# A change to a kernel

A Trainium2 kernel in Tile. Each change is traced through the code before it is run; then its result is given, and at the end why.

## The reference

~~~python
import math
import jax, jax.numpy as jnp
from jax import lax
import numpy as np
D_MODEL = 2048
BATCH = 1
SEQ = 512
DEPTH = 1
CHUNK = 64
Q_BLOCK = 128
EPS = 1e-6
SB_HEADS = 8
SB_HEAD_DIM = 128
SB_WIDTH = SB_HEADS * SB_HEAD_DIM
MLA_HEADS = 8
MLA_NOPE_DIM = 128
MLA_ROPE_DIM = 64
MLA_QK_DIM = MLA_NOPE_DIM + MLA_ROPE_DIM
MLA_V_DIM = 128
MLA_WIDTH = MLA_HEADS * MLA_V_DIM
Q_LORA_RANK = 512
KV_LORA_RANK = 256
ROPE_THETA = 10000.0
D_MIX = SB_WIDTH + MLA_WIDTH
IN_SPLITS = (SB_WIDTH, SB_WIDTH, SB_WIDTH, SB_WIDTH,
             Q_LORA_RANK, KV_LORA_RANK, MLA_ROPE_DIM, MLA_WIDTH)
D_IN = sum(IN_SPLITS)
kernel_name = 'hybrid_stickbreak_mla_block'
def rms_norm(x, w):
    xf = x.astype(jnp.float32)
    y = xf * lax.rsqrt(jnp.mean(xf * xf, axis=-1, keepdims=True) + EPS)
    return (y * w.astype(jnp.float32)).astype(x.dtype)
def rope_tables(positions):
    inv_freq = ROPE_THETA ** (-jnp.arange(0, MLA_ROPE_DIM, 2, dtype=jnp.float32) / MLA_ROPE_DIM)
    ang = positions.astype(jnp.float32)[..., None] * inv_freq
    return jnp.cos(ang), jnp.sin(ang)
def apply_rope(x, cos, sin):
    x1, x2 = jnp.split(x.astype(jnp.float32), 2, axis=-1)
    out = jnp.concatenate([x1 * cos - x2 * sin, x2 * cos + x1 * sin], axis=-1)
    return out.astype(x.dtype)
def to_heads(t, n_heads):
    b, s, _ = t.shape
    return t.reshape(b, s, n_heads, -1).transpose(0, 2, 1, 3)
def from_heads(t):
    b, h, s, d = t.shape
    return t.transpose(0, 2, 1, 3).reshape(b, s, h * d)
def stick_breaking_attention(q, k, v):
    seq, d = q.shape[2], q.shape[3]
    scale = 1.0 / math.sqrt(d)
    outs = []
    for b0 in range(0, seq, Q_BLOCK):
        kl = b0 + Q_BLOCK
        z = jnp.einsum('bhqd,bhkd->bhqk', q[:, :, b0:kl], k[:, :, :kl]).astype(jnp.float32) * scale
        t_idx = b0 + jnp.arange(Q_BLOCK)[:, None]
        s_idx = jnp.arange(kl)[None, :]
        before = s_idx < t_idx
        log_keep = jnp.where(before, jax.nn.log_sigmoid(-z), 0.0)
        later = lax.cumsum(log_keep, axis=3, reverse=True) - log_keep
        a = jnp.where(before, jnp.exp(jax.nn.log_sigmoid(z) + later), 0.0)
        outs.append(jnp.einsum('bhqk,bhkd->bhqd', a.astype(v.dtype), v[:, :, :kl]))
    return jnp.concatenate(outs, axis=2)
def chunk_causal_softmax_attention(q, k, v):
    seq, d = q.shape[2], q.shape[3]
    scale = 1.0 / math.sqrt(d)
    outs = []
    for b0 in range(0, seq, Q_BLOCK):
        kl = b0 + Q_BLOCK
        s_ = jnp.einsum('bhqd,bhkd->bhqk', q[:, :, b0:kl], k[:, :, :kl]).astype(jnp.float32) * scale
        t_chunk = (b0 + jnp.arange(Q_BLOCK))[:, None] // CHUNK
        s_chunk = jnp.arange(kl)[None, :] // CHUNK
        s_ = jnp.where(s_chunk <= t_chunk, s_, -jnp.inf)
        p = jax.nn.softmax(s_, axis=-1)
        outs.append(jnp.einsum('bhqk,bhkd->bhqd', p.astype(v.dtype), v[:, :, :kl]))
    return jnp.concatenate(outs, axis=2)
def hybrid_layer(x, cos, sin, pre_norm_w, w_in, q_norm_w, w_q_up, kv_norm_w, w_kv_up, w_out, post_norm_w):
    b, s, _ = x.shape
    h = rms_norm(x, pre_norm_w)
    proj = h @ w_in
    split_pts = tuple(int(i) for i in np.cumsum(IN_SPLITS)[:-1])
    sb_q, sb_k, sb_v, sb_gate, c_q, c_kv, k_rope, mla_gate = jnp.split(proj, split_pts, axis=-1)
    o_a = from_heads(stick_breaking_attention(to_heads(sb_q, SB_HEADS),
                                              to_heads(sb_k, SB_HEADS),
                                              to_heads(sb_v, SB_HEADS)))
    q_full = (rms_norm(c_q, q_norm_w) @ w_q_up).reshape(b, s, MLA_HEADS, MLA_QK_DIM)
    q_nope, q_rot = jnp.split(q_full, [MLA_NOPE_DIM], axis=-1)
    q_rot = apply_rope(q_rot, cos[:, :, None, :], sin[:, :, None, :])
    kv = (rms_norm(c_kv, kv_norm_w) @ w_kv_up).reshape(b, s, MLA_HEADS, MLA_NOPE_DIM + MLA_V_DIM)
    k_nope, v_mla = jnp.split(kv, [MLA_NOPE_DIM], axis=-1)
    k_rot = apply_rope(k_rope, cos, sin)
    k_rot = jnp.broadcast_to(k_rot[:, :, None, :], (b, s, MLA_HEADS, MLA_ROPE_DIM))
    q_mla = jnp.concatenate([q_nope, q_rot], axis=-1).transpose(0, 2, 1, 3)
    k_mla = jnp.concatenate([k_nope, k_rot], axis=-1).transpose(0, 2, 1, 3)
    o_b = from_heads(chunk_causal_softmax_attention(q_mla, k_mla, v_mla.transpose(0, 2, 1, 3)))
    mixed = jnp.concatenate([o_a * jax.nn.silu(sb_gate), o_b * jax.nn.silu(mla_gate)], axis=-1)
    y = mixed @ w_out
    return x + rms_norm(y, post_norm_w)
def setup_inputs(seed: int = 0) -> dict:
    key = jax.random.key(seed)
    ks = jax.random.split(key, 12)
    f32 = jnp.float32
    x = jax.random.normal(ks[0], (BATCH, SEQ, D_MODEL), f32)
    positions = jnp.broadcast_to(jnp.arange(SEQ, dtype=jnp.int32)[None, :], (BATCH, SEQ))
    pre_norm_w = 1.0 + 0.05 * jax.random.normal(ks[1], (DEPTH, D_MODEL), f32)
    w_in = jax.random.normal(ks[2], (DEPTH, D_MODEL, D_IN), f32) * D_MODEL ** -0.5
    q_norm_w = 1.0 + 0.05 * jax.random.normal(ks[3], (DEPTH, Q_LORA_RANK), f32)
    w_q_up = jax.random.normal(ks[4], (DEPTH, Q_LORA_RANK, MLA_HEADS * MLA_QK_DIM), f32) * Q_LORA_RANK ** -0.5
    kv_norm_w = 1.0 + 0.05 * jax.random.normal(ks[5], (DEPTH, KV_LORA_RANK), f32)
    w_kv_up = jax.random.normal(ks[6], (DEPTH, KV_LORA_RANK, MLA_HEADS * (MLA_NOPE_DIM + MLA_V_DIM)), f32) * KV_LORA_RANK ** -0.5
    w_out = jax.random.normal(ks[7], (DEPTH, D_MIX, D_MODEL), f32) * D_MIX ** -0.5
    post_norm_w = 1.0 + 0.05 * jax.random.normal(ks[8], (DEPTH, D_MODEL), f32)
    return {'x': x, 'positions': positions, 'pre_norm_w': pre_norm_w, 'w_in': w_in,
            'q_norm_w': q_norm_w, 'w_q_up': w_q_up, 'kv_norm_w': kv_norm_w, 'w_kv_up': w_kv_up,
            'w_out': w_out, 'post_norm_w': post_norm_w}
def reference(x, positions, pre_norm_w, w_in, q_norm_w, w_q_up, kv_norm_w, w_kv_up, w_out, post_norm_w):
    cos, sin = rope_tables(positions)
    for i in range(DEPTH):
        x = hybrid_layer(x, cos, sin, pre_norm_w[i], w_in[i], q_norm_w[i], w_q_up[i],
                         kv_norm_w[i], w_kv_up[i], w_out[i], post_norm_w[i])
    return x
_drawn_inputs = setup_inputs
def setup_inputs(seed=0):
    import zlib
    import numpy as np
    out = dict(_drawn_inputs(seed))
    spreads = {}
    factors = {'q_norm_w': 8.0, 'kv_norm_w': 5.421}
    for name, (base, spread) in spreads.items():
        noise = np.random.default_rng([zlib.crc32(name.encode()), seed]).standard_normal(out[name].shape)
        drawn = base * np.exp(spread * noise) if base else spread * noise
        out[name] = __import__('jax').numpy.asarray(drawn.astype(out[name].dtype))
    for name, factor in factors.items():
        out[name] = (out[name] * factor).astype(out[name].dtype)
    return out
~~~

## The kernel

This version passes the check below.

~~~python
import math
from contextlib import ExitStack
import numpy as np
import concourse.bass as bass
import concourse.tile as tile
from concourse import mybir
from concourse._compat import with_exitstack
F32 = mybir.dt.float32
F32R = mybir.dt.float32r
BF16 = mybir.dt.bfloat16
I32 = mybir.dt.int32
AF = mybir.ActivationFunctionType
ALU = mybir.AluOpType
AX = mybir.AxisListType
PSUM = bass.MemoryType.PSUM
P = 128
S = 512
D = 2048
NK = D // P
NB = S // P
H = 8
EPS = 1e-6
NEG = -1.0e30
SB_SCALE = 1.0 / math.sqrt(128.0)
MLA_SCALE = 1.0 / math.sqrt(192.0)
MAGIC = 12582912.0
TWO_PI = 2.0 * math.pi
SIN_MAX = 3.1415925
SLOTS = {"g": 48, "q4": 4, "row": 6, "tr": 4, "t": 4, "gt": 2, "mv": 4, "qrt": 8}
N_RAW = 4
N_WARM = 10
N_HI = 3
def _bits(v, n):
    m, e = math.frexp(v)
    return math.ldexp(float(round(math.ldexp(m, n))), e - n)
def _parts(v, widths):
    out = []
    for n in widths:
        c = _bits(v, n)
        out.append(c)
        v -= c
    out.append(v)
    return out
@with_exitstack
def block(ctx: ExitStack, tc: tile.TileContext, a: dict):
    nc = tc.nc
    act, dve, pool, pe = nc.scalar, nc.vector, nc.gpsimd, nc.tensor
    const = ctx.enter_context(tc.tile_pool(name="const", bufs=1))
    gen = ctx.enter_context(tc.tile_pool(name="gen", bufs=1))
    dram = ctx.enter_context(tc.tile_pool(name="dram", bufs=1, space=bass.MemoryType.DRAM))
    ring = ctx.enter_context(tc.tile_pool(name="ring", bufs=N_RAW))
    tiny = ctx.enter_context(tc.tile_pool(name="tiny", bufs=16))
    psum = ctx.enter_context(tc.tile_pool(name="psum", bufs=4, space=PSUM))
    def g(name, dt=F32, tag="g"):
        return gen.tile([P, S], dt, tag=tag, name=name, bufs=SLOTS[tag])
    def bank(name, dt=F32):
        return psum.tile([P, S], dt, tag="ps", name=name, bufs=4)
    def zbank(name, dt=F32):
        return psum.tile([P, S], dt, tag="z", name=name, bufs=2)
    def tbank(name, dt=F32):
        return psum.tile([P, S], dt, tag="t", name=name, bufs=2)
    def sm(name):
        return g(name, tag="row")[:, :P]
    def tn(name, n=1):
        return tiny.tile([P, n], F32, tag="tiny", name=name)
    def load(out, in_):
        tc.keep_in_program_order(nc.sync.dma_start(out=out, in_=in_))
    def tokens(t, b):
        return t[:, b * P:(b + 1) * P]
    def split(hi, lo, src, scale=None, pin=False):
        if scale is None:
            i = act.copy(out=hi, in_=src)
            j = dve.tensor_tensor(out=lo, in0=src, in1=hi.bitcast(F32), op=ALU.subtract)
            if pin:
                tc.keep_in_program_order(i)
                tc.keep_in_program_order(j)
        else:
            act.activation(out=hi, in_=src, func=AF.Copy, scale=scale)
            dve.scalar_tensor_tensor(out=lo, in0=src, scalar=scale, in1=hi.bitcast(F32), op0=ALU.mult, op1=ALU.subtract)
    def weights(src, n):
        raw = ring.tile([P, 1024], F32, tag="raw", name="raw", bufs=N_RAW)
        load(out=raw[:, :n], in_=src)
        hi = ring.tile([P, 1024], F32R, tag="whi", name="whi", bufs=N_HI)
        lo = ring.tile([P, 1024], F32R, tag="wlo", name="wlo", bufs=N_HI)
        split(hi[:, :n], lo[:, :n], raw[:, :n])
        return hi, lo
    def small_weights(src, n, pin=False):
        raw = ring.tile([P, 768], F32, tag="mraw", name="mraw", bufs=1)
        pool.dma_start(out=raw[:, :n], in_=src)
        hi = ring.tile([P, 768], F32R, tag="mhi", name="mhi", bufs=1)
        lo = ring.tile([P, 768], F32R, tag="mlo", name="mlo", bufs=1)
        split(hi[:, :n], lo[:, :n], raw[:, :n], pin=pin)
        return hi, lo
    def mm(out, lhsT, rhs, start, stop, **kw):
        tc.keep_in_program_order(pe.matmul(out=out, lhsT=lhsT, rhs=rhs, start=start, stop=stop, **kw))
    def transpose(out, in_, identity):
        tc.keep_in_program_order(pe.transpose(out, in_, identity))
    def mm3(out, sth, stl, mvh, mvl, first, last, **kw):
        mm(out, sth, mvh, first, False, **kw)
        mm(out, sth, mvl, False, False, **kw)
        mm(out, stl, mvh, False, last, **kw)
    pre_w = const.tile([P, NK], F32, name="pre_w")
    nc.scalar.dma_start(out=pre_w, in_=a["pre_w"])
    mhalf = const.tile([P, NB], F32, name="mhalf")
    pool.memset(mhalf, -0.5)
    zero = const.tile([P, 1], F32, name="zero")
    pool.memset(zero, 0.0)
    warm = tn("warm")
    act.activation(out=warm, in_=zero, func=AF.Square)
    ones = const.tile([P, P], F32, name="ones")
    pool.memset(ones, 1.0)
    ident = const.tile([P, P], F32, name="ident")
    pool.affine_select(out=ident, in_=ones, compare_op=ALU.is_equal, fill=0.0, base=0, pattern=[[-1, P]], channel_multiplier=1)
    ident_r = const.tile([P, P], F32R, name="ident_r")
    zeros = sm("zeros")
    pool.memset(zeros, 0.0)
    m_sb = const.tile([P, P], F32, name="m_sb")
    pool.affine_select(out=m_sb, in_=zeros, compare_op=ALU.is_gt, fill=NEG, base=0, pattern=[[-1, P]], channel_multiplier=1)
    rstd_bc = const.tile([P, S], F32, name="rstd_bc")
    def rms_factor(name, ss, n, cols):
        m = tn(name + "_m", cols)
        dve.tensor_scalar(out=m, in0=ss, scalar1=1.0 / n, scalar2=EPS, op0=ALU.mult, op1=ALU.add)
        r = const.tile([P, cols], F32, name=name)
        pool.tensor_tensor(out=r, in0=m, in1=mhalf[:, :cols], op=ALU.pow)
        return r
    idle = g("idle", BF16)
    dve.memset(idle, 0.0)
    wb = zbank("warm_ps")
    for _ in range(N_WARM):
        mm(wb, idle[:, :P], idle, True, True)
    hh, hl = [], []
    ssx = const.tile([P, NB, 4], F32, name="ssx")
    x_pieces = [(b, i) for b in range(NB) for i in range(4)]
    def load_h(k, cuts=(slice(0, S),)):
        xk = g(f"xt{k}")
        hi, lo = g(f"hh{k}", F32R), g(f"hl{k}", F32R)
        hh.append(hi)
        hl.append(lo)
        for c in cuts:
            load(out=xk[:, c], in_=a["xt"][k][:, c])
            split(hi[:, c], lo[:, c], xk[:, c], scale=pre_w[:, k:k + 1])
            yield
    def square_x(n):
        for b, i in x_pieces[:n]:
            xx = g(f"xs{b}_{i}")
            load(out=xx, in_=a["x"][b * P:(b + 1) * P, i * S:(i + 1) * S])
            act.activation(out=xx, in_=xx, func=AF.Square, accum_out=ssx[:, b, i:i + 1])
        del x_pieces[:n]
    def group_proj(src, width, banks, first=False):
        cuts = [(0, 1), (1, 2)] if first else [(0, 2)]
        cuts += [(k, k + 2) for k in range(2, NK, 2)]
        for k0, k1 in cuts:
            parts = []
            if first:
                parts = [load_h(k, (slice(0, 256), slice(256, S)) if k == 0 else (slice(0, S),)) for k in range(k0, k1)]
                for p_ in parts:
                    next(p_)
            i, o = k0 // 2, (k0 % 2) * width
            wh, wl = weights(src[i, :, o:o + (k1 - k0) * width], (k1 - k0) * width)
            for p_ in parts:
                next(p_, None)
            for k in range(k0, k1):
                c = slice((k - k0) * width, (k - k0 + 1) * width)
                if first and k == 0:
                    for st, mv in ((hh, wh), (hl, wh), (hh, wl)):
                        for b in range(NB):
                            mm(banks[b][:, :width], tokens(st[k], b), mv[:, c], st is hh and mv is wh, False)
                    continue
                for b in range(NB):
                    mm3(banks[b][:, :width], tokens(hh[k], b), tokens(hl[k], b), wh[:, c], wl[:, c], k == 0, k == NK - 1)
                    yield
            if first and k0 >= 4:
                square_x(3)
    def column_proj(t, out):
        for half in range(2):
            wh, wl = weights(a["w_t"][t, half], 1024)
            for j in range(8):
                k = half * 8 + j
                c = slice(j * P, (j + 1) * P)
                mm3(out, wh[:, c], wl[:, c], hh[k], hl[k], k == 0, k == NK - 1)
                yield
    cq_banks = [zbank("cq") for _ in range(2)] + [tbank("cq") for _ in range(2)]
    for _ in group_proj(a["w_cq"], 512, cq_banks, first=True):
        pass
    pos_i = tiny.tile([P, NB], I32, tag="tinyi", name="pos_i", bufs=1)
    pool.dma_start(out=pos_i, in_=a["pos"])
    pos = tn("pos", NB)
    tc.keep_in_program_order(dve.tensor_copy(out=pos, in_=pos_i))
    freq = sm("freq")[:, :32]
    pool.dma_start(out=freq, in_=a["freq"])
    ang = sm("ang")
    for b in range(NB):
        tc.keep_in_program_order(dve.tensor_scalar(out=ang[:, b * 32:(b + 1) * 32], in0=freq, scalar1=pos[:, b:b + 1], scalar2=None, op0=ALU.mult))
    def rounded(src, scale, name):
        t = sm(name)
        dve.tensor_scalar(out=t, in0=src, scalar1=scale, scalar2=MAGIC, op0=ALU.mult, op1=ALU.add)
        dve.tensor_scalar(out=t, in0=t, scalar1=-MAGIC, scalar2=None, op0=ALU.add)
        return t
    def fma(out, x, c, y):
        dve.scalar_tensor_tensor(out=out, in0=x, scalar=c, in1=y, op0=ALU.mult, op1=ALU.add)
    def turns(n, unit, name):
        c1, c2, c3 = _parts(math.fmod(unit / TWO_PI, 1.0), (12, 12))
        t = sm(name)
        dve.tensor_scalar(out=t, in0=n, scalar1=c1, scalar2=None, op0=ALU.mult)
        w = rounded(t, 1.0, name + "w")
        dve.tensor_tensor(out=t, in0=t, in1=w, op=ALU.subtract)
        fma(t, n, c2, t)
        fma(t, n, c3, t)
        return t
    def reduced(r, name):
        w = rounded(r, 1.0 / TWO_PI, name)
        for p_ in _parts(TWO_PI, (12, 12)):
            fma(r, w, -p_, r)
    big = rounded(ang, 2.0 ** -20, "big")
    fma(ang, big, -2.0 ** 20, ang)
    f1 = turns(big, 2.0 ** 20, "f1")
    mid = rounded(ang, 2.0 ** -8, "mid")
    fma(ang, mid, -2.0 ** 8, ang)
    f2 = turns(mid, 2.0 ** 8, "f2")
    dve.tensor_tensor(out=f1, in0=f1, in1=f2, op=ALU.add)
    reduced(ang, "w1")
    fma(ang, f1, TWO_PI, ang)
    reduced(ang, "w2")
    dve.tensor_scalar(out=ang, in0=ang, scalar1=SIN_MAX, scalar2=-SIN_MAX, op0=ALU.min, op1=ALU.max)
    sin = sm("sin")
    tc.keep_in_program_order(act.activation(out=sin, in_=ang, func=AF.Sin))
    neg = sm("neg")
    dve.tensor_scalar(out=neg, in0=ang, scalar1=-1.0, scalar2=None, op0=ALU.mult)
    dve.tensor_tensor(out=ang, in0=ang, in1=neg, op=ALU.max)
    dve.tensor_scalar(out=ang, in0=ang, scalar1=-1.0, scalar2=math.pi / 2, op0=ALU.mult, op1=ALU.add)
    cos = sm("cos")
    act.activation(out=cos, in_=ang, func=AF.Sin)
    tabs = {}
    for nm, s in (("k", 1.0), ("q", MLA_SCALE)):
        ct = const.tile([P, NB, 2, 32], F32, name="cos_" + nm)
        st = const.tile([P, NB, 2, 32], F32, name="sin_" + nm)
        cv, sv = cos.rearrange("p (b f) -> p b f", b=NB), sin.rearrange("p (b f) -> p b f", b=NB)
        for half in range(2):
            dve.tensor_scalar(out=ct[:, :, half, :], in0=cv, scalar1=s, scalar2=None, op0=ALU.mult)
            dve.tensor_scalar(out=st[:, :, half, :], in0=sv, scalar1=s if half else -s, scalar2=None, op0=ALU.mult)
        tabs[nm] = (ct, st)
    ss = const.tile([P, NB], F32, name="ss")
    dve.tensor_reduce(out=ss, in_=ssx, axis=AX.X, op=ALU.add)
    rstd = rms_factor("rstd", ss, D, NB)
    rq_pos = const.tile([P, NB], F32, name="rq_pos")
    dve.tensor_scalar(out=rq_pos, in0=rstd, scalar1=SB_SCALE, scalar2=None, op0=ALU.mult)
    rq_neg = const.tile([P, NB], F32, name="rq_neg")
    dve.tensor_scalar(out=rq_neg, in0=rstd, scalar1=-SB_SCALE, scalar2=None, op0=ALU.mult)
    dve.tensor_copy(out=ident_r, in_=ident)
    q_w = const.tile([P, 4], F32, name="q_w")
    pool.dma_start(out=q_w, in_=a["q_w"])
    kv_w = const.tile([P, 2], F32, name="kv_w")
    pool.dma_start(out=kv_w, in_=a["kv_w"])
    def latent(banks, n, width, name):
        ssl = const.tile([P, NB], F32, name=name + "ss")
        cs = []
        for b in range(NB):
            c = g(f"{name}{b}")
            dve.tensor_scalar(out=c[:, :width], in0=banks[b][:, :width], scalar1=rstd[:, b:b + 1], scalar2=None, op0=ALU.mult)
            junk = g("junk", tag="tr")
            act.activation(out=junk[:, :n], in_=c[:, :n], func=AF.Square, accum_out=ssl[:, b:b + 1])
            cs.append(c)
        return cs, ssl
    def latent_scale(cs, r, n):
        for b in range(NB):
            dve.tensor_scalar(out=cs[b][:, :n], in0=cs[b][:, :n], scalar1=r[:, b:b + 1], scalar2=None, op0=ALU.mult)
    def latent_t(cs, c, new_bank, w, name):
        tp = new_bank("tpc")
        for b in range(NB):
            transpose(tokens(tp, b), cs[b][:, c * P:(c + 1) * P], ident)
        hi, lo = g(f"{name}h{c}", F32R), g(f"{name}l{c}", F32R)
        split(hi, lo, tp, scale=w[:, c:c + 1])
        return hi, lo
    done = {}
    def gate(t, name):
        ps = bank("gps")
        yield from column_proj(t, ps)
        gr = g(name, tag="gt")
        dve.tensor_tensor(out=gr, in0=ps, in1=rstd_bc, op=ALU.mult)
        sg = g("sg", tag="tr")
        act.activation(out=sg, in_=gr, func=AF.Sigmoid)
        dve.tensor_tensor(out=gr, in0=gr, in1=sg, op=ALU.mult)
        return gr
    def sb_values(grp):
        banks = [bank(f"v{grp}_{b}") for b in range(NB)]
        yield from group_proj(a["w_v"][grp], S, banks)
        out = []
        for b in range(NB):
            hi, lo = g(f"vh{grp}_{b}", F32R), g(f"vl{grp}_{b}", F32R)
            split(hi, lo, banks[b], scale=rstd[:, b:b + 1])
            out.append((hi, lo))
        return out
    def sb_queries(h):
        ps = bank("qp")
        yield from column_proj(h * 3, ps)
        qh, ql = g("qh", F32R, "q4"), g("ql", F32R, "q4")
        split(qh, ql, ps)
        return qh, ql
    def sb_keys(h):
        ps = bank("kp")
        yield from column_proj(h * 3 + 1, ps)
        kr = g("kr", tag="tr")
        dve.tensor_tensor(out=kr, in0=ps, in1=rstd_bc, op=ALU.mult)
        kh, kl = g("kh", F32R, "q4"), g("kl", F32R, "q4")
        split(kh, kl, kr)
        return kh, kl
    ssy = [const.tile([P, 5], F32, name=f"ssy{b}") for b in range(NB)]
    ypw = [{} for _ in range(NB)]
    y_tags = iter(["q4"] * 4 + ["row"] * 6 + ["gt"] * 2 + ["g"] * 4)
    def square_sum(b, ps, junk):
        n = pieces[b]
        pieces[b] += 1
        act.activation(out=junk, in_=ps, func=AF.Square, scale=1.0 / math.sqrt(D), accum_out=ssy[b][:, n:n + 1])
    pieces = [0] * NB
    def out_piece(b, at, ps, pw, junk=None):
        w = ps.shape[1]
        square_sum(b, ps, (zbank("junk") if junk is None else junk)[:, :w])
        y = g(f"y{b}", tag=next(y_tags))[:, :w]
        dve.tensor_tensor(out=y, in0=ps, in1=pw, op=ALU.mult)
        ypw[b][at] = y
    def sum_piece(b, at, ps, u, pw, junk):
        w = ps.shape[1]
        y = g(f"y{b}", tag=next(y_tags))[:, :w]
        dve.tensor_tensor(out=y, in0=ps, in1=u, op=ALU.add)
        square_sum(b, y, junk[:, :w])
        dve.tensor_tensor(out=y, in0=y, in1=pw, op=ALU.mult)
        ypw[b][at] = y
    def post_weight(gi, tag="tr"):
        pw = g("pw", tag=tag)
        load(out=pw, in_=a["post_w"][0:1, gi * S:(gi + 1) * S].broadcast_to([P, S]))
        return pw
    HALF = S // 2
    w_sums = [[dram.tile([4, P, 1024], F32, name=f"w_sums{u}_{n}") for n in range(4)] for u in range(2)]
    a_sums = [(dram.tile([P, S], F32, name=f"s12_{j}"), dram.tile([P, HALF], F32, name=f"s4_{j}")) for j in range(H)]
    w_parts = {}
    def load_weight_parts(u, j):
        i, c = j // 2, slice((j % 2) * S, (j % 2 + 1) * S)
        w_parts[u, j] = []
        for gi, k in ((0, 0), (1, 0), (1, 4), (0, 4)):
            t = g("wsum", tag="qrt")
            tc.keep_in_program_order(pool.dma_start(out=t, in_=a["w_o"][2 * u + gi, k + i][:, c]))
            w_parts[u, j].append(t)
    def weight_sums(u, j):
        i, c = j // 2, slice((j % 2) * S, (j % 2 + 1) * S)
        b11, b12, b22, b21 = w_parts.pop((u, j))
        for n, (out, x, y) in ((0, (b11, b12, b11)), (2, (b12, b22, b12)), (1, (b22, b22, b11)), (3, (b21, b21, b22))):
            tc.keep_in_program_order(dve.tensor_tensor(out=out, in0=x, in1=y, op=ALU.subtract))
            tc.keep_in_program_order(pool.dma_start(out=w_sums[u][n][i][:, c], in_=out))
    def from_dram(src, w=S):
        t = g("mx", tag="mv")[:, :w]
        pool.dma_start(out=t, in_=src)
        return t
    def head_sums(h, x, y):
        t, s4 = g("st", tag="mv"), g("st4", tag="mv")[:, :HALF]
        s1, s2 = t[:, :HALF], t[:, HALF:]
        dve.tensor_tensor(out=s1, in0=x[:, HALF:], in1=y[:, HALF:], op=ALU.add)
        dve.tensor_tensor(out=s2, in0=s1, in1=x[:, :HALF], op=ALU.subtract)
        dve.tensor_tensor(out=s4, in0=y[:, :HALF], in1=s2, op=ALU.subtract)
        pool.dma_start(out=a_sums[h][0], in_=t)
        pool.dma_start(out=a_sums[h][1], in_=s4)
    k1, s12, k2, s4s = [], [], [], []
    def latent_parts(js, tag, steps=2):
        xs = []
        for j in js:
            x = from_dram(mixed[H + j])
            xs.append(x)
        for x in xs:
            fill(steps)
            tc.keep_in_program_order(dve.tensor_tensor(out=x[:, HALF:], in0=x[:, :HALF], in1=x[:, HALF:], op=ALU.subtract))
            hi, lo = g("k1h", F32R, tag), g("k1l", F32R, tag)
            split(hi, lo, x, pin=True)
            k1.append((hi, lo))
    def other_parts():
        srcs = [(a_sums[j][0], S) for j in range(H)] + [(a_sums[j][1], HALF) for j in range(H)] + [(mixed[j], S) for j in range(H)]
        ahead = [from_dram(*srcs[n]) for n in range(3)]
        for n in range(3 * H):
            x = ahead.pop(0)
            if H <= n < 2 * H:
                hl4 = g("s4", F32R)
                split(hl4[:, :HALF], hl4[:, HALF:], x, pin=True)
                s4s.append(hl4)
            else:
                hi, lo = g("kh", F32R), g("kl", F32R)
                split(hi, lo, x, pin=True)
                (s12 if n < H else k2).append((hi, lo))
            if n + 3 < 3 * H:
                ahead.append(from_dram(*srcs[n + 3]))
            if n < H or n >= 2 * H or n % 2:
                yield
    kept = []
    def keep_weights():
        def loaded(j):
            t = g("wk", tag="mv")
            load(out=t, in_=a["w_o"][2, 4 + j // 2][:, (j % 2) * S:(j % 2 + 1) * S])
            return t
        raws = [loaded(0), loaded(1)]
        for j in range(8):
            if j + 2 < 8:
                raws.append(loaded(j + 2))
            tag = ("qrt", "g")[j % 2]
            hi, lo = g("woh", F32R, tag), g("wol", F32R, tag)
            split(hi, lo, raws.pop(0), pin=True)
            kept.append((hi, lo))
            yield
    x_rows = {}
    def load_x(b0):
        for b in (b0, b0 + 1):
            x_rows[b] = []
            for i in range(4):
                xr = g("xr")
                load(out=xr, in_=a["x"][b * P:(b + 1) * P, i * S:(i + 1) * S])
                x_rows[b].append(xr)
                if i % 2:
                    yield
    def factor(which, j, r):
        lo_, hi_ = slice(r * P, (r + 1) * P), slice(HALF + r * P, HALF + (r + 1) * P)
        if which == "S4":
            return s4s[j][:, lo_], s4s[j][:, hi_]
        of, c = {"A11": (k1, lo_), "S3": (k1, hi_), "S1": (s12, lo_), "S2": (s12, hi_), "A12": (k2, lo_), "A22": (k2, hi_)}[which]
        return of[j][0][:, c], of[j][1][:, c]
    def product(banks, which, srcs, start, stop, beside=iter(())):
        for i in range(4):
            wh, wl = weights(srcs[i], 1024)
            next(beside, None)
            for j in (2 * i, 2 * i + 1):
                s_ = slice((j % 2) * S, (j % 2 + 1) * S)
                for r in range(2):
                    mm3(banks[r], *factor(which, j, r), wh[:, s_], wl[:, s_], start and j == 0, stop and j == 7,
                        skip_group_check=True)
                    yield
    def out_columns(u):
        w11, w21, w22 = ([a["w_o"][2 * u + gi, k + i] for i in range(4)] for gi, k in ((0, 0), (0, 4), (1, 4)))
        t1, t2, t3, t4 = w_sums[u]
        at = (2 * u * S, (2 * u + 1) * S)
        parts = other_parts() if u == 0 else iter(())
        x = [bank("sx") for _ in range(2)]
        yield from product(x, "A11", w11, True, False, parts)
        s1 = [g("s1", tag="t") for _ in range(2)]
        s15 = [g("s15", tag="t") for _ in range(2)]
        for r in range(2):
            act.copy(out=s1[r], in_=x[r])
        v = [bank("sv") for _ in range(2)]
        yield from product(v, "S3", t3, True, False, parts)
        z = [zbank("sz") for _ in range(2)]
        beside = parts if u == 0 else keep_weights()
        yield from product(z, "S1", t1, True, True, beside)
        for r in range(2):
            dve.tensor_tensor(out=s15[r], in0=z[r], in1=s1[r], op=ALU.add)
        y = [tbank("sy") for _ in range(2)]
        yield from product(y, "S2", t2, True, True, beside)
        for r in range(2):
            dve.tensor_tensor(out=s1[r], in0=y[r], in1=s1[r], op=ALU.add)
            dve.tensor_tensor(out=s15[r], in0=y[r], in1=s15[r], op=ALU.add)
        pws = [post_weight(2 * u), post_weight(2 * u + 1)]
        junk = g("junk", tag="tr")
        for r in range(2):
            sum_piece(2 + r, at[1], v[r], s15[r], pws[1], junk)
        z = [zbank("sz") for _ in range(2)]
        yield from product(z, "S4", w22, True, True, parts if u == 0 else load_x(2))
        for r in range(2):
            sum_piece(r, at[1], z[r], s15[r], pws[1], junk)
        yield from product(v, "A22", t4, False, True, iter(()) if u == 0 else load_x(0))
        for r in range(2):
            sum_piece(2 + r, at[0], v[r], s1[r], pws[0], junk)
        if u == 0:
            yield from product(x, "A12", w21, False, True)
            for r in range(2):
                out_piece(r, at[0], x[r], pws[0], junk)
            return
        for b in (2, 3):
            residual(b)
        for b in (0, 1):
            for j in range(8):
                mm3(x[b], *factor("A12", j, b), *kept[j], False, j == 7, skip_group_check=True)
                yield
            out_piece(b, at[0], x[b], pws[0], junk)
            residual(b, b == 1)
    def residual(b, tail=False):
        xs = x_rows[b]
        n = pieces[b]
        part = tn("part")
        dve.tensor_reduce(out=part, in_=ssy[b][:, :n - 1], axis=AX.X, op=ALU.add)
        dve.tensor_scalar(out=part, in0=part, scalar1=EPS, scalar2=None, op0=ALU.add)
        r2 = tn("r2")
        pool.tensor_tensor(out=r2, in0=ssy[b][:, n - 1:n], in1=part, op=ALU.add)
        pool.tensor_tensor(out=r2, in0=r2, in1=mhalf[:, :1], op=ALU.pow)
        for i, (at, y) in enumerate(sorted(ypw[b].items())):
            w = y.shape[1]
            o = xs[at // S][:, at % S:at % S + w]
            if tail and i == 1:
                act.activation(out=y, in_=y, func=AF.Copy, scale=r2)
                pool.tensor_tensor(out=o, in0=y, in1=o, op=ALU.add)
            else:
                dve.scalar_tensor_tensor(out=o, in0=y, scalar=r2, in1=o, op0=ALU.mult, op1=ALU.add)
            (nc.sync, nc.scalar)[i % 2].dma_start(out=a["out"][b * P:(b + 1) * P, at:at + w], in_=o)
    def filler():
        yield from group_proj(a["w_ckv"], 320, kv_banks)
        done["ckv",] = True
        for h in range(H):
            done["mgate", h] = yield from gate(24 + h, "mg")
        for h in range(H):
            if h % 4 == 0:
                done["v", h // 4] = yield from sb_values(h // 4)
            done["q", h] = yield from sb_queries(h)
            done["k", h] = yield from sb_keys(h)
            done["gate", h] = yield from gate(h * 3 + 2, "gt")
        for u in range(2):
            yield from out_columns(u)
    steps = filler()
    taken = [0]
    def fill(n):
        for _ in range(n):
            next(steps, None)
        taken[0] += n
    def need(*key):
        while key not in done:
            fill(1)
        return done[key]
    def rotary_queries(grp, new_bank):
        ct, st = tabs["q"]
        shape = [P, 4, 2, 32]
        raw = ring.tile([P, 1024], F32, tag="raw", name="raw", bufs=N_RAW)
        load(out=raw, in_=a["w_qr"][grp])
        ws = []
        for i in range(2):
            tag = ("q4", "t")[grp]
            hi, lo = g("wqh", F32R, tag), g("wql", F32R, tag)
            split(hi, lo, raw[:, i * S:(i + 1) * S])
            ws.append((hi, lo))
        ps = [new_bank("qrp") for _ in range(2)]
        for c in range(4):
            if c == 0:
                fill(5)
            wh, wl = ws[c // 2]
            s_ = slice((c % 2) * 256, (c % 2 + 1) * 256)
            for b in range(NB):
                o = ps[b // 2][:, (b % 2) * 256:(b % 2 + 1) * 256]
                mm3(o, tokens(cq[c][0], b), tokens(cq[c][1], b), wh[:, s_], wl[:, s_], c == 0 and b % 2 == 0, c == 3 and b % 2 == 1,
                    skip_group_check=True)
        stacks = []
        for b in range(NB):
            x = ps[b // 2][:, (b % 2) * 256:(b % 2 + 1) * 256].rearrange("p (h s f) -> p h s f", h=4, s=2)
            uw = g("qru", tag="tr")
            u4, w4 = (uw[:, i * 256:(i + 1) * 256].rearrange("p (h s f) -> p h s f", h=4, s=2) for i in range(2))
            dve.tensor_tensor(out=u4, in0=x, in1=ct[:, b].unsqueeze(1).broadcast_to(shape), op=ALU.mult)
            dve.tensor_tensor(out=w4, in0=x[:, :, ::-1, :], in1=st[:, b].unsqueeze(1).broadcast_to(shape), op=ALU.mult)
            dve.tensor_tensor(out=uw[:, :256], in0=uw[:, :256], in1=uw[:, 256:], op=ALU.add)
            u3 = uw[:, :256].rearrange("p (h f) -> p h f", h=4)
            q2 = g("qst", F32R, "row")
            q4 = q2.rearrange("p (h s f) -> p h s f", h=4, s=2)
            split(q4[:, :, 0, :], q4[:, :, 1, :], u3)
            stacks.append(q2)
        return stacks
    def rotary_turn(stacks):
        out = []
        for h in range(4):
            tp = zbank("qtp", F32R)
            for b in range(NB):
                transpose(tokens(tp, b), tokens(stacks[b], h), ident_r)
            t = g("qrt", F32R, "qrt")
            act.copy(out=t, in_=tp.bitcast(F32))
            out.append(t)
            fill(2)
        return out
    cqs, ssq = latent(cq_banks, 512, 512, "cq")
    latent_scale(cqs, rms_factor("rcq", ssq, 512, NB), 512)
    kv_banks = [bank("ckv") for _ in range(NB)]
    fill(20)
    cq = []
    for c in range(4):
        cq.append(latent_t(cqs, c, tbank, q_w, "cqt"))
        fill(2)
    stacks = [rotary_queries(0, zbank), rotary_queries(1, tbank)]
    fill(2)
    qrs = rotary_turn(stacks[0])
    fill(4)
    qrs += rotary_turn(stacks[1])
    rb_ps = zbank("rb_ps")
    for b in range(NB):
        dg = sm("dg")
        dve.tensor_scalar(out=dg, in0=ident, scalar1=rstd[:, b:b + 1], scalar2=None, op0=ALU.mult)
        mm(tokens(rb_ps, b), ones, dg, True, True)
    act.copy(out=rstd_bc, in_=rb_ps)
    while ("ckv",) not in done:
        fill(1)
    ckvs, sskv = latent(kv_banks, 256, 320, "ckv")
    ct, st = tabs["k"]
    kst = []
    for b in range(NB):
        x = ckvs[b][:, 256:320].rearrange("p (s f) -> p s f", s=2)
        uw = g("kru", tag="tr")
        u, w = (uw[:, i * 64:(i + 1) * 64].rearrange("p (s f) -> p s f", s=2) for i in range(2))
        dve.tensor_tensor(out=u, in0=x, in1=ct[:, b], op=ALU.mult)
        dve.tensor_tensor(out=w, in0=x[:, ::-1, :], in1=st[:, b], op=ALU.mult)
        dve.tensor_tensor(out=u, in0=u, in1=w, op=ALU.add)
        ks = g("krs", F32R, "row")
        for i in range(2):
            split(ks[:, i * 64:(i + 1) * 64], ks[:, P + i * 64:P + (i + 1) * 64], uw[:, :64])
        kst.append(ks)
    latent_scale(ckvs, rms_factor("rckv", sskv, 256, NB), 256)
    def row_tiles(name):
        t0, t1, t2 = (g(name, tag="row") for _ in range(3))
        return [t0[:, 384:], t1[:, :256], t0[:, :384], t2]
    class Weighted:
        def __init__(self, rows, vals, c0):
            self.rows, self.vals, self.c0, self.av, self.t = rows, vals, c0, None, {}
        def turn(self, j):
            tp = tbank("tp")
            for b in range(j, NB):
                transpose(tokens(tp, b), self.rows[b][:, j * P:(j + 1) * P], ident)
            th, tl = g("th", F32R, "t"), g("tl", F32R, "t")
            if j == NB - 1:
                pool.memset(tokens(th, 2).bitcast(F32), 0.0)
                pool.memset(tokens(tl, 2).bitcast(F32), 0.0)
            split(th[:, j * P:], tl[:, j * P:], tp[:, j * P:])
            self.t[j] = th, tl
        def add(self, j):
            if j == 0:
                self.av = tbank("av")
            lo_col = min(j, 2) * P
            (th, tl), (vh, vl) = self.t.pop(j), self.vals[j]
            c = slice(self.c0, self.c0 + P)
            mm3(self.av[:, lo_col:], vh[:, c], vl[:, c], th[:, lo_col:], tl[:, lo_col:], j == 0, j == NB - 1)
        def finish(self, gt):
            out = g("mix", tag="tr")
            dve.tensor_tensor(out=out, in0=self.av, in1=gt, op=ALU.mult)
            return out
    def put_aside(i, t):
        pool.dma_start(out=mixed[i], in_=t)
    def mla_values(pair):
        wh, wl = small_weights(a["w_kvv"][pair], 512)
        out = []
        for b in range(NB):
            ps = zbank("mv")
            for c in range(2):
                s_ = slice(c * 256, (c + 1) * 256)
                mm3(ps[:, :256], tokens(ckv[c][0], b), tokens(ckv[c][1], b), wh[:, s_], wl[:, s_], c == 0, c == 1)
            v = g("mv", F32R, "mv")
            split(v[:, :256], v[:, 256:], ps[:, :256])
            out.append((v[:, :256], v[:, 256:]))
            fill(1)
        return out
    class Latent:
        def __init__(self, h):
            self.w = small_weights(a["w_head"][h], 768, pin=h == 0)
            self.qr = qrs[h]
        def queries(self):
            wh, wl = self.w
            ps = zbank("mqp")
            for c in range(4):
                s_ = slice(c * P, (c + 1) * P)
                mm3(ps, wh[:, s_], wl[:, s_], cq[c][0], cq[c][1], c == 0, c == 3)
            self.q = g("mqh", F32R, "q4"), g("mql", F32R, "q4")
            split(*self.q, ps, scale=MLA_SCALE)
        def keys(self):
            wh, wl = self.w
            ps = zbank("mkp")
            for c in range(2):
                s_ = slice(512 + c * P, 512 + (c + 1) * P)
                mm3(ps, wh[:, s_], wl[:, s_], ckv[c][0], ckv[c][1], c == 0, c == 1)
            self.k = g("mkh", F32R, "q4"), g("mkl", F32R, "q4")
            split(*self.k, ps)
            self.rows = row_tiles("p")
        def scores(self, b):
            (qh, ql), (kh, kl) = self.q, self.k
            n = (b + 1) * P
            w = max(n, 256)
            z = zbank("mz")
            mm3(z[:, :w], tokens(qh, b), tokens(ql, b), kh[:, :w], kl[:, :w], True, False)
            mm(z[:, :w], tokens(self.qr, b), krh[:, :w], False, False)
            mm(z[:, :w], tokens(self.qr, b), krl[:, :w], False, True)
            dve.memset(z[:64, n - 64:n], NEG)
            nm, sm_, ri = tn("nm"), tn("sm"), tn("ri")
            dve.tensor_reduce(out=nm, in_=z[:, :n], axis=AX.X, op=ALU.max, negate=True)
            p_ = self.rows[b]
            act.activation(out=p_, in_=z[:, :n], func=AF.Exp, bias=nm, accum_out=sm_)
            dve.reciprocal(out=ri, in_=sm_)
            dve.tensor_scalar(out=p_, in0=p_, scalar1=ri, scalar2=None, op0=ALU.mult)
    mixed = [dram.tile([P, S], F32, name=f"mixed{i}") for i in range(2 * H)]
    heads = {0: Latent(0)}
    fill(8)
    ktp = [zbank("ktp", F32R) for _ in range(2)]
    krt = []
    for i in range(2):
        for b in range(NB):
            transpose(tokens(ktp[i], b), tokens(kst[b], i), ident_r)
        t = g("krt", F32R)
        act.copy(out=t, in_=ktp[i].bitcast(F32))
        krt.append(t)
    krh, krl = krt
    ckv = []
    for c in range(2):
        fill(1)
        ckv.append(latent_t(ckvs, c, tbank, kv_w, "ckvt"))
    vals = {}
    for h in range(H + 1):
        cur = nxt = None
        if h < H:
            nxt = heads[h] if h in heads else heads.setdefault(h, Latent(h))
            nxt.queries()
        if h:
            cur = Weighted(heads[h - 1].rows, vals[(h - 1) // 2], ((h - 1) % 2) * P)
            cur.turn(0)
        if nxt:
            nxt.keys()
        else:
            fill(2)
        fill(2)
        if cur:
            cur.add(0)
            cur.turn(1)
        fill(2)
        if h == 0:
            fill(2)
        if nxt:
            nxt.scores(0)
            nxt.scores(1)
        else:
            fill(1)
        if cur:
            cur.add(1)
            cur.turn(2)
        fill(3)
        if nxt:
            nxt.scores(2)
        if cur:
            cur.add(2)
            cur.turn(3)
        fill(2)
        if nxt:
            nxt.scores(3)
        fill(1)
        if cur:
            cur.add(3)
            put_aside(H + h - 1, cur.finish(need("mgate", h - 1)))
        if h < H and h % 2 == 0:
            fill(2)
            vals[h // 2] = mla_values(h // 2)
            fill(2)
        fill(max(0, 4 * NK + NK * (h + 2) - taken[0]))
    def load_parts(j):
        for u in range(2):
            load_weight_parts(u, j)
    w_todo = {0: [0, 1], 1: [2], 2: [3], 3: [4], 4: [5, 6], 5: [7]}
    load_parts(0)
    for h in range(H):
        late = None
        for n, j in enumerate(w_todo.get(h, ())):
            if n:
                weight_sums(1, late)
                load_parts(j)
                fill(30)
            else:
                fill(10)
            weight_sums(0, j)
            late = j
        if h == H - 1:
            latent_parts(range(4, 8), "g")
        kh, kl = need("k", h)
        qh, ql = need("q", h)
        fill(4)
        rows = row_tiles("beta")
        x = from_dram(mixed[H + h])
        for b in range(NB):
            n = (b + 1) * P
            w = max(n, 256)
            z = zbank("z")
            mm3(z[:, :w], tokens(qh, b), tokens(ql, b), kh[:, :w], kl[:, :w], True, True)
            dve.tensor_tensor(out=z[:, n - P:n], in0=z[:, n - P:n], in1=m_sb, op=ALU.add)
            keep, prod, beta = g("keep", tag="tr"), g("prod", tag="tr"), rows[b]
            act.activation(out=keep[:, :n], in_=z[:, :n], func=AF.Sigmoid, scale=rq_neg[:, b:b + 1])
            act.activation(out=beta, in_=z[:, :n], func=AF.Sigmoid, scale=rq_pos[:, b:b + 1])
            dve.tensor_tensor_scan(out=prod[:, :n][:, ::-1], data0=keep[:, :n][:, ::-1], data1=zero.broadcast_to([P, n]),
                                   initial=1.0, op0=ALU.mult, op1=ALU.add)
            dve.tensor_tensor(out=beta[:, :n - 1], in0=beta[:, :n - 1], in1=prod[:, 1:n], op=ALU.mult)
            fill((1, 3, 3, 7)[b])
        if late is not None:
            weight_sums(1, late)
        if h == H - 2:
            latent_parts(range(4), "qrt", 0)
        cur = Weighted(rows, need("v", h // 4), (h % 4) * P)
        for j in range(NB):
            cur.turn(j)
            fill(3)
            cur.add(j)
        for j in w_todo.get(h + 1, ())[:1]:
            load_parts(j)
        out = cur.finish(need("gate", h))
        put_aside(h, out)
        head_sums(h, x, out)
    for _ in steps:
        pass
def _layout(x, positions, pre_norm_w, w_in, q_norm_w, w_q_up, kv_norm_w, w_kv_up, w_out, post_norm_w):
    def c(v):
        return np.ascontiguousarray(v)
    x, pos = np.asarray(x)[0], np.asarray(positions)[0]
    w = np.asarray(w_in)[0].reshape(NK, P, -1)
    wq, wkv = np.asarray(w_q_up)[0].reshape(4, P, H, 192), np.asarray(w_kv_up)[0].reshape(2, P, H, 256)
    cols = []
    for h in range(H):
        cols += [h * P, 1024 + h * P, 3072 + h * P]
    cols += [4928 + h * P for h in range(H)]
    w_t = np.stack([w[:, :, o:o + P].reshape(2, 8, P, P).transpose(0, 2, 1, 3).reshape(2, P, 1024) for o in cols])
    def grouped(o, n):
        return w[:, :, o:o + n].reshape(8, 2, P, n).transpose(0, 2, 1, 3).reshape(8, P, 2 * n)
    w_head = np.concatenate([
        wq[..., :128].transpose(2, 1, 0, 3).reshape(H, P, 512),
        wkv[..., :128].transpose(2, 1, 0, 3).reshape(H, P, 256),
    ], axis=2)
    return {
        "xt": c(x.T.reshape(NK, P, S)),
        "x": c(x),
        "pos": c(pos.reshape(NB, P).T),
        "pre_w": c(np.asarray(pre_norm_w)[0].reshape(NK, P).T),
        "q_w": c(np.asarray(q_norm_w)[0].reshape(4, P).T),
        "kv_w": c(np.asarray(kv_norm_w)[0].reshape(2, P).T),
        "post_w": c(np.asarray(post_norm_w)),
        "w_t": c(w_t),
        "w_v": c(np.stack([grouped(2048, 512), grouped(2560, 512)])),
        "w_cq": c(grouped(4096, 512)),
        "w_ckv": c(grouped(4608, 320)),
        "w_qr": c(wq[..., 128:].reshape(4, P, 2, 256).transpose(2, 1, 0, 3).reshape(2, P, 1024)),
        "w_head": c(w_head),
        "w_kvv": c(wkv[..., 128:].reshape(2, P, 4, 256).transpose(2, 1, 0, 3).reshape(4, P, 512)),
        "w_o": c(np.roll(np.asarray(w_out)[0], 1024, axis=0).reshape(8, 2, P, 4, 512).transpose(3, 0, 2, 1, 4).reshape(4, 8, P, 1024)),
        "freq": c(np.broadcast_to(np.float32(10000.0) ** (-np.arange(0, 64, 2, dtype=np.float32) / np.float32(64)), (P, 32))),
    }
def kernel(**inputs):
    import concourse.bacc as bacc
    from concourse.bass_utils import run_bass_kernel_spmd
    arrays = _layout(**inputs)
    nc = bacc.Bacc("TRN2", target_bir_lowering=False, num_devices=1, dynamic_dma_scratch_size=4096)
    aps = {n: nc.dram_tensor("in_" + n, v.shape, mybir.dt.from_np(v.dtype), kind="ExternalInput").ap() for n, v in arrays.items()}
    aps["out"] = nc.dram_tensor("out_0", (S, D), F32, kind="ExternalOutput").ap()
    with tile.TileContext(nc) as tc:
        block(tc, aps)
    r = run_bass_kernel_spmd(nc, [{"in_" + n: v for n, v in arrays.items()}], core_ids=[0])
    return r.results[0]["out_0"].reshape(1, S, D)
~~~

## The check

Each version is built for the chip and then run in the instruction-level simulator with its race detector on. The run must end, and the outputs must be finite and agree with the reference within bounds. A version can fail by a data race, a semaphore race, a deadlock, NaN or inf, wrong values, a read of memory that it has not written, or a refusal by the build. The simulator fills memory that was never written with NaN and refuses most reads of bytes that still belong to an earlier tile. Tile gives a tile its slot at its first write; tiles of one tag take their slots in the order in which the code first writes them, while other ready work may be reordered; a deadlock over slots is found when the kernel is built. The race detector takes semaphore waits and drains, with what follows from them, as order. Queue order serves between TensorE's matmuls and transposes, except in the row-tile case below; on another engine it does not order a compute instruction's write after an earlier compute instruction's read, whatever the distance. It also counts as data races, when nothing orders them, two engines on one PSUM bank and 32-partition quadrant, reads included; two matmuls from different row tiles of one tiling mode into one bank and quadrant; and two Pool instructions in which different Q7 cores both read or both write the same 16 partitions, the cores being counted from each operand's start partition. A wait on an engine's compute instruction covers its earlier compute instructions. Most reads of SBUF or PSUM bytes last written under another tensor's name are refused, padding included.

## Change 1, to the kernel above

~~~diff
--- before.py
+++ after.py
@@ -758,7 +758,7 @@
             latent_parts(range(4, 8), "g")
         kh, kl = need("k", h)
         qh, ql = need("q", h)
-        fill(4)
+        fill(6)
         rows = row_tiles("beta")
         x = from_dram(mixed[H + h])
         for b in range(NB):
~~~

### Trace

1. The diff has one hunk, in the head loop: `fill(4)` after `qh, ql = need("q", h)` becomes `fill(6)`. It adds two generator steps per head, before that head's scores. No shape, tag or operand changes. What moves is the filler's progress against the main code: among others `q4`, `tr`, `gt`, `mv` slots, the `ps` banks, and the point where `out_columns(0)` starts.

2. Fills per head after `need("k", h)`. `need` stops in the `next` call that sets `done["k", h]`, and that call runs on to the gate's first `yield`, so the gate stands at step 1. Scores add 1+3+3+7 = 14 and turns add 4·3 = 12. Before the change the stand at the end of a head is 1+4+14+12 = 31; after it, 1+6+14+12 = 33. `column_proj` yields 2·8 = 16 times, so step 17 finishes the gate and takes the next item's first step.

3. Does the next head's query overwrite `q4` too early? After the scores the stand is 21, which is q step 5 of the next head. The last turn's fill reaches 33, which is q step 17: `split(qh, ql, ps)` is emitted and k takes step 1. All scores of head h have been written in the code by then, so the old `qh`, `ql` have had their last reader. The gate still finishes in the `fill(7)` of b = 3 (14 to 21; before, 12 to 19), so `gr` and `sg` keep their place. This closes at `fill((1, 3, 3, 7)[b])` standing ahead of the turns.

4. Middle heads. At h = 3 the item after the gate is `sb_values(1)`, 64 steps, and head 3 ends at v step 17. Head 4 adds 10 and 30, reaching 57, and `need` carries on to k. Head 5 starts at k step 1, `fill(10)` gives 11, and `need` finishes k. Head 6 starts at k step 1 with no leading fill. In each case `need("k", h)` still has work, so the stand is reset to gate step 1 and the extra steps do not pile up.

5. Head 7. It starts at k step 1. `latent_parts(range(4, 8), "g")` fills 4·2 = 8, to k step 9; `need` brings gate step 1. `fill(6)` gives 7, the scores 8, 11, 14, 21, and the turns 24, 27, 30, 33. Step 33 is step 17 of `out_columns(0)`, since nothing else follows the last gate. Before the change it was step 15.

6. Are the operands of A11 there? `k1` receives entries 0–3 in head 6 and 4–7 at the start of head 7, ahead of this point. `w_sums[0][2]`, named `t3`, has its last piece from `weight_sums(0, 7)` in head 5. Both close.

7. What does step 17 touch? `product(x, "A11", ...)` yields 4·2·2 = 16 times and calls `next(beside, None)` at steps 1, 5, 9 and 13. Step 17 leaves it, emits `act.copy(out=s1[r], in_=x[r])`, and enters `product(v, "S3", t3, ...)`, whose first trip makes the fifth `next` on `parts`.

8. `other_parts` by hand: `ahead` starts with srcs 0, 1, 2. Call 1 (n = 0) appends srcs[3]; calls 2, 3 and 4 append srcs[4], [5] and [6]. Call 5 (n = 4) runs `ahead.append(from_dram(*srcs[n + 3]))` with index 7, which is `a_sums[7][0]`. Who has written it? Only `head_sums(7, x, out)`, through `pool.dma_start(out=a_sums[h][0], in_=t)`. That call comes after `cur.add(3)`, `finish` and `put_aside`, while step 17 falls in the fill between `turn(3)` and `add(3)` of head 7. The read is therefore written in the code ahead of the only writer of `s12_7`.

9. Can dependency tracking repair this? It follows the order of the code: the read has no earlier writer, and the later write is ordered behind it at most. The old count, 15, stopped after call 4, which reads `a_sums[6][0]`, written in head 6. Step 16 would still have been safe; 17 is the first that is not.

10. Remaining place, `mv`, 4 slots: at that point `x` of head 7 and srcs 5, 6, 7 are live, and `st` waits for the split of srcs[5], which needs nothing from `head_sums`. No slot cycle is seen there.

11. Weighing: the read of `s12_7` before any write is fixed by the step count and holds on every schedule. The 4 KB-class row data would be NaN fill and would feed `s12[7]`, hence S1 and S2; NaN in the output would be a consequence of that first fault. A builder complaint over a tile read before its first write is possible but not shown. The forecast is a read of memory never written.

Verdict before the run: it reads memory that it has not written, or goes out of bounds (chance of passing: 4 in 100).

### Result

The version produced NaN or inf.

~~~text
NonfiniteError: s12_7_614 has 65536 nan elements, 100%
~~~

## Trying a fix

Step 8 of the trace found it: `s12_7_614` is `a_sums[7][0]`, and its 65536 NaN elements are the whole 128 by 512 tile. This repair keeps head 7 below step 17 of `out_columns(0)` until `head_sums`, while the added fills before the scores stay.

~~~diff
--- before.py
+++ after.py
@@ -782,5 +782,5 @@
         for j in range(NB):
             cur.turn(j)
-            fill(3)
+            fill(3 if h < H - 1 or j < NB - 1 else 1)
             cur.add(j)
         for j in w_todo.get(h + 1, ())[:1]:
~~~

Head 7 now stands at 21, 24, 27, 30 and 31, so `out_columns(0)` stops at step 15 with four calls on `parts`; the last reads `a_sums[6][0]`. The fifth follows `head_sums(7, x, out)`. `fill(6)` stays in every head. The remaining risk is slots: two A11 steps move ahead of the turns, yet the `g` and `mv` tiles they wait for have their last readers already written. A second fault hidden in earlier heads seems unlikely. Chance of passing: 90 in 100.

The patched version passed the check.

The run confirms that the patched version builds, draws no report and agrees with the reference; it was not run on a chip. The patch cures the fault: `srcs[7]` is now loaded by the closing `for _ in steps`, after its writer. It gives up two filler steps in head 7's last turn, where `fill(3)` becomes 1, so that head ends at the old count. The two extra steps before its scores stay. Trimming its `fill(7)` would also serve.

## Why change 1 failed

The deciding rule is that Tile tracks dependencies in the order in which the code writes the accesses. A load written ahead of a tile's only writer is held back by nothing, and the NaN fill is the check's. Before the change, the count of 31 protected these lines: head 7 stopped two steps short of the load, which was left to the closing `for _ in steps`. On a chip. It would be harmed (not run): it would load stale DRAM bytes into `s12[7]`.

The trace in hindsight. The cause was reached; the forecast expected the fault to be reported as a read of unwritten memory, with NaN "a consequence", and the message reports it as NaN in `s12_7` itself.

Steps 5, 7 and 8 decided it, and their counts hold: 33 − 16 = 17, calls at steps 1, 5, 9, 13 and 17, and 4 + 3 = 7.

False words: step 11, "The 4 KB-class row data": a row is 512·4 = 2048 bytes and the tile 262144. Step 6 lists `t3` among the operands of A11; A11 takes its weights from `w11`, and `t3` serves the S3 product. Nothing turned on either.

The result bears out step 9 and settles step 11's doubt: the build did not refuse the early read. Step 10's forecast of no slot cycle holds too: a deadlock over slots is found when the kernel is built, and the changed version got past the build. The pass of the patched version shows no second fault in the heads that keep all the added steps.

To carry over. When a change alters how many generator steps are drawn before a point, count the last trip to the exact step and check that every tile read up to that step already has its writer earlier in the code.
